# A change to a kernel

A Trainium2 kernel in Tile. Each change is traced through the code before it is run; then its result is given, and at the end why.

## The inputs

From the reference program:

~~~python
D_MODEL = 2048
BATCH = 1
SEQ = 256
DEPTH = 1
MIX_W = D_MODEL
DN_HEADS = 8
DN_HEAD_DIM = MIX_W // (2 * DN_HEADS)
DN_W = DN_HEADS * DN_HEAD_DIM
SB_HEADS = 8
SB_HEAD_DIM = MIX_W // (2 * SB_HEADS)
SB_W = SB_HEADS * SB_HEAD_DIM
CONV_K = 4
DN_CHUNK = 64
SB_BLOCK = 128
D_FF = ((8 * D_MODEL // 3 + 255) // 256) * 256
PLE_DIM = 256
RMS_EPS = 1e-6
L2_EPS = 1e-6
IN_SIZES = (DN_W, DN_W, DN_W, DN_W, DN_HEADS, DN_HEADS, SB_W, SB_W, SB_W)
IN_COLS = sum(IN_SIZES)
IN_SPLITS = tuple(int(s) for s in np.cumsum(IN_SIZES)[:-1])
kernel_name = "hybrid_deltanet_stickbreaking_macaron_block"
_drawn_inputs = setup_inputs
def setup_inputs(seed: int = 0) -> dict:
    key = jax.random.key(seed)
    ks = jax.random.split(key, 24)
    f32 = jnp.float32
    nrm = lambda k, shape, fan_in: jax.random.normal(k, shape, f32) * (fan_in ** -0.5)
    gain = lambda k, shape: 1.0 + 0.02 * jax.random.normal(k, shape, f32)
    dt = jnp.exp(jax.random.uniform(ks[20], (DEPTH, DN_HEADS), f32, np.log(1e-3), np.log(1e-1)))
    return {
        "x": jax.random.normal(ks[0], (BATCH, SEQ, D_MODEL), f32),
        "p": jax.random.normal(ks[1], (DEPTH, BATCH, SEQ, PLE_DIM), f32),
        "ffn1_norm": gain(ks[2], (DEPTH, D_MODEL)),
        "ffn1_w_gu": nrm(ks[3], (DEPTH, D_MODEL, 2 * D_FF), D_MODEL),
        "ffn1_w_down": nrm(ks[4], (DEPTH, D_FF, D_MODEL), D_FF),
        "mix_norm": gain(ks[5], (DEPTH, D_MODEL)),
        "w_in": nrm(ks[6], (DEPTH, D_MODEL, IN_COLS), D_MODEL),
        "dn_conv": nrm(ks[7], (DEPTH, CONV_K, 3 * DN_W), CONV_K),
        "dn_a_log": jnp.log(jax.random.uniform(ks[8], (DEPTH, DN_HEADS), f32, 1.0, 16.0)),
        "dn_dt_bias": dt + jnp.log(-jnp.expm1(-dt)),
        "dn_out_norm": gain(ks[9], (DEPTH, DN_HEAD_DIM)),
        "w_out": nrm(ks[10], (DEPTH, MIX_W, D_MODEL), MIX_W),
        "ffn2_norm": gain(ks[11], (DEPTH, D_MODEL)),
        "ffn2_w_gu": nrm(ks[12], (DEPTH, D_MODEL, 2 * D_FF), D_MODEL),
        "ffn2_w_down": nrm(ks[13], (DEPTH, D_FF, D_MODEL), D_FF),
        "ple_norm": gain(ks[14], (DEPTH, D_MODEL)),
        "ple_w_gate": nrm(ks[15], (DEPTH, D_MODEL, D_MODEL), D_MODEL),
        "ple_w_proj": nrm(ks[16], (DEPTH, PLE_DIM, D_MODEL), PLE_DIM),
        "final_norm": gain(ks[17], (D_MODEL,)),
    }
def setup_inputs(seed=0):
    import zlib
    import numpy as np
    out = dict(_drawn_inputs(seed))
    spreads = {}
    factors = {'ffn1_norm': 6.215,
     'mix_norm': 3.966,
     'dn_out_norm': 22.244,
     'ffn2_norm': 22.129,
     'ple_norm': 200.0,
     'final_norm': 22.538,
     'ple_w_gate': 30.872,
     'p': 8.0,
     'ple_w_proj': 8.0}
    for name, (base, spread) in spreads.items():
        noise = np.random.default_rng([zlib.crc32(name.encode()), seed]).standard_normal(out[name].shape)
        drawn = base * np.exp(spread * noise) if base else spread * noise
        out[name] = __import__('jax').numpy.asarray(drawn.astype(out[name].dtype))
    for name, factor in factors.items():
        out[name] = (out[name] * factor).astype(out[name].dtype)
    return out
~~~

## The kernel

This version passes the check below. Parts that the changes do not touch are left out, as marked.

~~~python
from contextlib import ExitStack
import numpy as np
import concourse.bass as bass
import concourse.tile as tile
from concourse import mybir
from concourse._compat import with_exitstack
from concourse.masks import make_identity
F32 = mybir.dt.float32
F32R = mybir.dt.float32r
AF = mybir.ActivationFunctionType
ALU = mybir.AluOpType
AX = mybir.AxisListType
P = 128
T = 256
D = 2048
DFF = 5632
NB = 512
KD = D // P
KF = DFF // P
H = 8
LEAD = 2
PARTS = ((0, 3), (3, 7), (7, 11))
NS = 4
NS_DOWN = tuple(3 if i1 - i0 == 4 else 2 for i0, i1 in PARTS)
W_IN_ORDER = (2, 0, 4, 3, 1, 5, 8, 10, 12, 9, 11, 13, 6, 7)
NS_BEHIND = 2
NS_OUT = 2
PLAIN = {"1": 2, "2": 1}
EPS = 1e-6
QSCALE = P ** -0.5
@with_exitstack
def block_kernel(ctx, tc, a, out):
    nc = tc.nc
    PSUM = bass.MemoryType.PSUM
    cp = ctx.enter_context(tc.tile_pool(name="cp", bufs=1))
    wp = ctx.enter_context(tc.tile_pool(name="wp", bufs=1))
    act = ctx.enter_context(tc.tile_pool(name="act", bufs=1))
    sm = ctx.enter_context(tc.tile_pool(name="sm", bufs=1))
    ps = ctx.enter_context(tc.tile_pool(name="ps", bufs=1, space=PSUM))
    def mm_ps(name):
        return ps.tile([P, NB], F32, tag="mm", name=name, bufs=4)
    def mx_ps(name):
        return ps.tile([P, NB], F32, tag="mx", name=name, bufs=4)
    lanes = Lanes(4)
    dr = ctx.enter_context(tc.tile_pool(name="dr", bufs=1, space=bass.MemoryType.DRAM))
    def weight_pair(src, pool=wp, bufs=3, parts=1):
        raw = wp.tile([P, 2, NB], F32, tag="raw", name="raw", bufs=4)
        hi = pool.tile([P, 2, NB], F32R, tag="whi", name="whi", bufs=bufs)
        lo = pool.tile([P, 2, NB], F32R, tag="wlo", name="wlo", bufs=bufs)
        for i in range(parts):
            j = slice(2 * i // parts, 2 * (i + 1) // parts)
            nc.sync.dma_start(out=raw[:, j, :], in_=src[:, j, :])
        for i in range(parts):
            j = slice(2 * i // parts, 2 * (i + 1) // parts)
            nc.scalar.copy(hi[:, j, :], raw[:, j, :])
            nc.vector.tensor_tensor(out=lo[:, j, :], in0=raw[:, j, :], in1=hi[:, j, :], op=ALU.subtract)
        return hi, lo
    order, split, done = [], [], [0, 0]
    def next_weights():
# ... lines 60 to 72 left out
        return split.pop(0)[1]
    def accumulate(outs, xs, nk):
        for g in range(nk // 2):
            whi, wlo = next_weights()
# ... lines 77 to 85 left out
            lanes.step()
    def products(ps_t, t, xs, ws, n):
        for g, (whi, wlo) in enumerate(ws):
            for j in range(2):
                k = 2 * g + j
                xh, xl = xs(k)
                c = slice(t * P, (t + 1) * P)
                nc.tensor.matmul(ps_t, xh[:, c], whi[:, j, n], start=k == 0, stop=False)
                nc.tensor.matmul(ps_t, xh[:, c], wlo[:, j, n], start=False, stop=False)
                nc.tensor.matmul(ps_t, xl[:, c], whi[:, j, n], start=False, stop=k == 2 * len(ws) - 1)
    zero = act.tile([P, NB], F32, tag="junk", name="zero", bufs=1)
    nc.vector.memset(zero[:, 0:P], 0.0)
    idle = mx_ps("idle")
    for _ in range(10):
        nc.tensor.matmul(idle[:, 0:P], zero[:, 0:P], zero[:, 0:P], start=True, stop=True)
    fill = sm.tile([P, 64], F32, tag="fill", name="fill")
    nc.gpsimd.memset(fill, 0.0)
    gains = cp.tile([P, 4, KD], F32, tag="gains", name="gains")
    nc.scalar.dma_start(out=gains, in_=a["gains"])
    h = act.tile([P, 2, D], F32, tag="h", name="h")
    ident = cp.tile([P, P], F32, tag="ident", name="ident")
    make_identity(nc, ident)
    mhalf = cp.tile([P, 2 * H], F32, tag="mhalf", name="mhalf")
    nc.vector.memset(mhalf, -0.5)
    warm = cp.tile([P, 16], F32, tag="warm", name="warm")
    nc.scalar.copy(warm, mhalf)
    def new_nT():
        hi = [act.tile([P, 4, T], F32R, tag="nTh", name="nTh", bufs=4) for _ in range(4)]
        lo = [act.tile([P, 4, T], F32R, tag="nTl", name="nTl", bufs=4) for _ in range(4)]
        return hi, lo
    def picker(hi, lo):
        return lambda k: (hi[k // 4][:, k % 4, :], lo[k // 4][:, k % 4, :])
    def split_scaled(hi, lo, src, gain):
        nc.scalar.activation(hi, src, AF.Copy, scale=gain)
        nc.vector.scalar_tensor_tensor(out=lo, in0=src, scalar=gain, in1=hi.bitcast(F32),
                                       op0=ALU.mult, op1=ALU.subtract)
    def transposed(src, dst=None):
        scr = dr.tile([P, 2, 4, P], F32, tag="scr", name="scr", bufs=2)
        tmp = [act.tile([P, 4, P], F32, tag="nat", name="tb", bufs=4) for _ in range(2)]
# ... lines 125 to 131 left out
        if dst is None:
            dst = [act.tile([P, 4, P], F32, tag="nat", name="tT", bufs=4) for _ in range(2)]
# ... lines 134 to 142 left out
        return dst
    def norm_block_behind(nT, which, j, tmp):
        hi, lo = nT
        yield
        tT = tmp()
        yield from transposed(lambda t: h[:, t, block(j)], tT)
        for kk in range(4):
            split_scaled(*(n[j][:, kk, :].rearrange("p (t q y) -> p (t q) y", t=2, q=4) for n in (hi, lo)),
                         tT[:, :, :, 32 * kk:32 * kk + 32].rearrange("p t q y -> p (t q) y"),
                         gains[:, which, 4 * j + kk:4 * j + kk + 1])
            if kk == 1:
                yield
    def norm_block(nT, which, j, tmp, new=mx_ps):
        if j < 3:
            lanes.add(0, norm_block_behind(nT, which, j, tmp))
            return
        hi, lo = nT
        for kk in range(2):
            tr = new("tr_n")
            for q in range(2):
                k = 4 * j + 2 * kk + q
                for t in range(2):
                    nc.tensor.transpose(tr[:, q * T + t * P:q * T + (t + 1) * P],
                                        h[:, t, k * P:(k + 1) * P], ident)
            for q in range(2):
                k = 4 * j + 2 * kk + q
                split_scaled(hi[j][:, 2 * kk + q, :], lo[j][:, 2 * kk + q, :],
                             tr[:, q * T:(q + 1) * T], gains[:, which, k:k + 1])
    def sumsq(stat, t, c, col):
        n = c.stop - c.start
        junk = act.tile([P, NB], F32, tag="junk", name="junk", bufs=1)
        nc.scalar.activation(junk[:, 0:n], h[:, t, c], AF.Square, accum_out=stat[:, t, col:col + 1])
    def block(j):
        return slice(j * NB, (j + 1) * NB)
    def new_stat():
        st = sm.tile([P, 2, 5], F32, tag="stat", name="stat", bufs=2)
        nc.vector.memset(st, 0.0)
        return st
    def rstd(stat, t=None):
        st, n = (stat, 2) if t is None else (stat[:, t:t + 1, :], 1)
        r = sm.tile([P, n], F32, tag="rstd", name="rstd", bufs=2)
        nc.vector.tensor_reduce(out=r, in_=st, axis=AX.X, op=ALU.add)
        nc.vector.tensor_scalar(out=r, in0=r, scalar1=1.0 / D, scalar2=EPS, op0=ALU.mult, op1=ALU.add)
        r2 = sm.tile([P, n], F32, tag="rstd2", name="rstd2", bufs=2)
        nc.gpsimd.tensor_tensor(out=r2, in0=r, in1=mhalf[:, 0:n], op=ALU.pow)
        return r2
    current, sides = [None], {}
    class Group:
        def __init__(self, kind, part, src, quarters, ns, bank, nb=0):
            self.kind, self.part, self.src, self.ns, self.nb, self.bank = kind, part, src, ns, nb, bank
            self.quarters, self.raw, self.first = quarters, {}, False
            self.last = part == len(PARTS) - 1
            self.banks = self.follower = None
            self.plain = [(b, g) for b in range(2) for g in range(ns, len(src[0]))]
            if kind == "dn" and nb == 0:
                self.plain.sort(key=lambda x: x[1] >= len(src[0]) - 2)
            elif kind == "behind":
                self.plain.sort(key=lambda x: x[1] // 2)
            self.sums = self.all_sums()
        def new_banks(self):
            new = mx_ps if self.bank else mm_ps
            self.banks = [new(x) for x in (("d0", "d1") * 2 if self.kind == "dn" else ("g0", "g1", "u0", "u1"))]
        def load(self, j, b):
            self.raw[j, b] = raw = current[0].tile([P, NS, NB], F32, tag=self.home[j, b], name="R")[:, 0:self.ns]
            self.queue.dma_start(out=raw, in_=self.quarters[b][j])
        def loads(self, last=None):
            free = [last.home[q] for q in ((0, 1), (1, 0), (1, 1), (0, 0))] if last else ["R0", "R1", "R2", "R3"]
            self.queue = nc.gpsimd if last else nc.sync
            use = (0, 0), (0, 1), (1, 1), (1, 0)
            self.home = dict(zip(use, free))
            return [("load", lambda q=q: self.load(*q)) for q in use]
        def all_sums(self):
            fp = current[0]
            def halved(j, b):
                w = self.raw[j, b]
                hi = fp.tile([P, NS, NB], F32R, tag="shi", name="shi", bufs=2)[:, 0:self.ns]
                lo = fp.tile([P, NS, NB], F32R, tag="slo", name="slo", bufs=2)[:, 0:self.ns]
                keep(nc.scalar.copy(hi, w))
                nc.vector.tensor_tensor(out=lo, in0=w, in1=hi, op=ALU.subtract)
                return hi, lo
            def keep(ins):
                return tc.keep_in_program_order(ins) if self.first == "2" else ins
            def add(x, y):
                keep(nc.vector.tensor_tensor(out=self.raw[x], in0=self.raw[x], in1=self.raw[y], op=ALU.add))
            def add_loaded(x, y):
                if self.first:
                    return add(x, y)
                nc.gpsimd.dma_start(out=self.raw[x], in_=self.quarters[y[1]][y[0]], accum_op=ALU.add)
            for i, q in enumerate(((0, 0), (0, 0), (0, 0), (0, 1), (1, 0), (1, 1), (0, 0))):
                ws = halved(*q)
                if i == 0:
                    add((0, 0), (0, 1))
                    add_loaded((0, 1), (1, 1))
                elif i == 1:
                    add((0, 0), (1, 1))
                elif i == 2:
                    add_loaded((0, 0), (1, 0))
                yield ws
        def product(self, i):
# ... lines 242 to 252 left out
            def add(out, x, op):
                part = act.tile([P, NB], F32, tag="nat", name="part", bufs=4)
                nc.scalar.copy(part, x)
                nc.vector.tensor_tensor(out=out, in0=out, in1=part, op=op)
# ... lines 257 to 259 left out
            elif i == 3:
                add(c21, c22, ALU.subtract)
                add(c22, c12, ALU.add)
    def sources(name, blk):
        q, pairs = a[name + "q"][blk], a[name][blk]
        return [q[:, :, g, :].rearrange("j p n -> p j n") for g in range(q.shape[2])] + \
            [pairs[g] for g in range(pairs.shape[0])], q
    def plain(group, b, g, xs):
        whi, wlo = next_weights()
        for j in range(2):
            k = 2 * g + j
            xh, xl = xs(k)
            st, sp = not group.ns and k == 0, k == 2 * len(group.src[b]) - 1
            for t in range(2):
                c = slice(t * P, (t + 1) * P)
                o = group.banks[2 * b + t]
                nc.tensor.matmul(o, xh[:, c], whi[:, j, :], start=st, stop=False, skip_group_check=True)
                nc.tensor.matmul(o, xh[:, c], wlo[:, j, :], start=False, stop=False, skip_group_check=True)
                nc.tensor.matmul(o, xl[:, c], whi[:, j, :], start=False, stop=sp, skip_group_check=True)
        lanes.step()
    def plan(n):
        groups = []
        for p, (i0, i1) in enumerate(PARTS):
            for i in range(i0, i1):
                plain = PLAIN[n]
                if i < plain:
                    src = [([a[f"w_gu{n}0"][2 * i + b][g] for g in range(KD // 2)], None) for b in range(2)]
                else:
                    src = [sources("w_gu" + n, 2 * (i - plain) + b) for b in range(2)]
                groups.append(Group("gu", p, [x[0] for x in src], [x[1] for x in src], NS if i >= plain else 0,
                                    len(groups) % 2))
            for nb in (0, 2):
                src = [sources(f"w_down{n}{p}", nb + b) for b in range(2)]
                groups.append(Group("dn", p, [x[0] for x in src], [x[1] for x in src], NS_DOWN[p], len(groups) % 2, nb))
        if n == "2":
            src = [sources("w_behind", b) for b in range(2)]
            groups.append(Group("behind", len(PARTS), [x[0] for x in src], [x[1] for x in src], NS_BEHIND,
                                len(groups) % 2))
        if n == "1":
            groups[0].plain.sort(key=lambda x: x[1])
        made, carried = [], []
        for i, group in enumerate(groups):
            group.follower = follower = groups[i + 1] if i + 1 < len(groups) else None
            after = groups[i + 2] if i + 2 < len(groups) else None
            n_plain = len(group.plain)
            at, loads, carried = [], {0: carried}, []
            if follower is not None and follower.ns:
                first = 8 if not group.ns else 4 if follower.kind == "behind" else \
                    1 if group.kind == follower.kind else 2
                at = [min(first + j, n_plain - 1) for j in range(7)]
                if not group.ns:
                    follower.first = n
                    loads.setdefault(max(at[0] - 5, 0), []).extend(follower.loads())
                if after is not None and after.ns:
                    *three, last = after.loads(follower)
                    for x, one in zip((4, 5, 6), three):
                        loads.setdefault(at[x], []).append(one)
                    carried = [last]
            todo = []
            for j, (b, g) in enumerate(group.plain):
                todo.append(("plain", (b, g)))
                order.append(("pair", group.src[b][g]))
                if group.kind == "behind" and g == KD // 2 - 1:
                    order.append(("pair", a["w_pp"][b]))
                for x in range(7):
                    if at and at[x] == j:
                        todo.append(("seventh", x))
                        order.append(("sum", follower))
                order.extend(loads.get(j, []))
            made.append((group, todo))
        return made
    def plan_out():
        src = [[a["w_out0"][b][g] for g in range(KD // 2)] for b in range(2)]
        one = Group("wo", 0, src, [None] * 2, 0, 0)
        src = [sources("w_out", b) for b in range(2)]
        two = Group("wo", 0, [x[0] for x in src], [x[1] for x in src], NS_OUT, 1, 2)
        one.follower, two.first = two, "wo"
        made = []
        for group in (one, two):
            todo = []
            for j, (b, g) in enumerate(group.plain):
                todo.append(("plain", (b, g)))
                order.append(("pair", group.src[b][g]))
                if group is one and 8 <= j < 15:
                    todo.append(("seventh", j - 8))
                    order.append(("sum", two))
                if group is one and j == 3:
                    order.extend(two.loads())
            made.append((group, todo))
        return made
    ffn_plan = {"1": plan("1")}
    order += [("pair", a["w_in"][blk][g]) for blk in W_IN_ORDER for g in range(KD // 2)]
    out_plan = plan_out()
    ffn_plan["2"] = plan("2")
    order += [("pair", a["w_pg"][2][g]) for g in range(KD // 2)] + [("pair", a["w_pp"][2])]
    order.append(("pair", a["w_pp"][3]))
    def halves(kind, his, los, ns, wait=0):
        for _ in range(wait):
            yield
        fp = current[0]
        sh = fp.tile([P, NS, 2, 2, P], F32R, tag="Sh", name="Sh")
        sl = fp.tile([P, NS, 2, 2, P], F32R, tag="Sl", name="Sl")
        def side(i, g):
            if i in (0, 4, 6):
                k, t = 2 * (g % 2) + (i > 0), i // 6
                c = slice(t * P, (t + 1) * P)
                return his[g // 2][:, k, c], los[g // 2][:, k, c]
            j, t = {1: (1, 1), 2: (0, 0), 3: (0, 1), 5: (1, 0)}[i]
            return sh[:, g, j, t, :], sl[:, g, j, t, :]
        sides[kind] = side
        for g0 in range(0, ns, 2):
# ... lines 371 to 376 left out
            if n == 2:
                x = fp.tile([P, 2 * NB], F32, tag="sil", name="S")
            else:
                x = act.tile([P, NB], F32, tag="nat", name="S", bufs=4)
# ... lines 381 to 391 left out
    def ffn(n, nT, r, scale, next_norm, stat):
        xs = picker(*nT)
        late = callable(r)
        with tc.tile_pool(name="ffn", bufs=1) as fp:
            hTh, hTl = [], []
            def down_input(u, sil, th, tl, last):
# ... lines 398 to 402 left out
                tb = fp.tile([P, 4, 2, P], F32, tag="tT", name="tb")
# ... lines 404 to 408 left out
                scr = dr.tile([P, 4, 2, P], F32, tag="scr2", name="scr2", bufs=2)
# ... lines 410 to 412 left out
                tT = fp.tile([P, 4, 2, P], F32, tag="tT", name="tT")
# ... lines 414 to 423 left out
            def gated(g):
                sil = fp.tile([P, 2, NB], F32, tag="sil", name="sil")
                for t in range(2):
                    nc.scalar.activation(sil[:, t, :], g[t], AF.Silu, scale=r[:, t:t + 1])
                return sil
# ... lines 429 to 431 left out
            for group, todo in ffn_plan[n]:
# ... lines 433 to 446 left out
                for kind, one in todo:
# ... lines 448 to 450 left out
                    b, g = one
                    plain(group, b, g, (lambda k: picker(hTh, hTl)(4 * i0 + k)) if dn else xs)
                    if g < len(group.src[b]) - 1:
                        continue
                    outs = group.banks[2 * b:2 * b + 2]
                    if dn:
                        nb = group.nb + b
                        for t in range(2):
# ... lines 459 to 461 left out
                            if group.last:
                                sumsq(stat, t, block(nb), nb)
                        if group.last:
                            norm_block(nxt, next_norm, nb, lambda: fp.tile([P, 2, 4, P], F32, tag="tT", name="tT"),
                                       mm_ps if group.follower or n == "2" else mx_ps)
                            lanes.advance(0)
                    elif b == 0:
                        if not late:
                            sil = gated(outs)
                    else:
                        if late:
                            r = r()
                            sil = gated(group.banks[0:2])
                            late = False
                        th = fp.tile([P, 4, T], F32R, tag="hTh", name="hTh", bufs=max(i1 - i0 for i0, i1 in PARTS))
                        tl = fp.tile([P, 4, T], F32R, tag="hTl", name="hTl", bufs=max(i1 - i0 for i0, i1 in PARTS))
                        hTh.append(th)
                        hTl.append(tl)
                        i0, i1 = PARTS[group.part]
                        last = (3 if i1 - i0 == 4 else 2) if len(hTh) == i1 else 0
                        gen = down_input(outs, sil, th, tl, last)
# ... lines 483 to 488 left out
    nT = new_nT()
    def load_x(k0):
        xp = act.tile([P, 2, T], F32, tag="nat", name="xT", bufs=4)
        if k0 == 0:
            nc.sync.dma_start(out=xp[:, 0, :], in_=a["xT"][:, 0, :])
            nc.scalar.dma_start(out=xp[:, 1, :], in_=a["xT"][:, 1, :])
        else:
            nc.sync.dma_start(out=xp, in_=a["xT"][:, k0:k0 + 2, :])
        for k in (k0, k0 + 1):
            split_scaled(nT[0][k // 4][:, k % 4, :], nT[1][k // 4][:, k % 4, :], xp[:, k - k0, :],
                         gains[:, 0, k:k + 1])
    stat = new_stat()
    r_first = []
    def first_loads():
        todo = [(t, j) for t in range(2) for j in range(4)]
        xs_at = {2 * k - 1 if k < 4 else k + 3: 2 * k for k in range(1, KD // 2)}
        for i in range(1, 16):
# ... lines 506 to 510 left out
            if 7 <= i < 15:
                t, j = todo[i - 7]
                sumsq(stat, t, block(j), j)
            yield
        r_first.append(rstd(stat))
    load_x(0)
    lanes.add(0, first_loads())
    def r1():
        lanes.drain()
        return r_first[0]
    stat2 = new_stat()
    nT = ffn("1", nT, r1, 0.5, 1, stat2)
    stat = stat2
    r = rstd(stat)
    stat = new_stat()
    nT = mixer(tc, nc, a, act, mm_ps, mx_ps, accumulate, picker, new_nT, norm_block, sumsq, block, lanes, transposed,
               nT, r, h, stat, ident, mhalf, out_plan, plain, halves, current)
    r = rstd(stat)
    stat = new_stat()
    nT = ffn("2", nT, r, 0.5, 3, stat)
    r = rstd(stat)
    with tc.tile_pool(name="fin", bufs=1) as fp:
        fg = fp.tile([P, D], F32, tag="fg", name="fg")
        nc.scalar.dma_start(out=fg, in_=a["final_norm"].broadcast_to([P, D]))
        ph = fp.tile([P, 2, T], F32R, tag="ph", name="ph")
        pl = fp.tile([P, 2, T], F32R, tag="pl", name="pl")
        def split_p():
            pT = act.tile([P, 2, T], F32, tag="nat", name="pT", bufs=4)
            nc.sync.dma_start(out=pT, in_=a["pT"])
            for _ in range(3):
                yield
            nc.scalar.copy(ph, pT)
            nc.vector.tensor_tensor(out=pl, in0=pT, in1=ph, op=ALU.subtract)
        lanes.add(2, split_p())
        stat = new_stat()
        hf = fp.tile([P, 2, D], F32, tag="hf", name="hf")
        xs = picker(*nT)
        def gated(e, gt, c, t, col):
            n = c.stop - c.start
            s = act.tile([P, NB], F32, tag="nat", name="sg", bufs=4)[:, 0:n]
            nc.scalar.activation(s, gt, AF.Sigmoid, scale=r[:, t:t + 1])
            nc.vector.tensor_tensor(out=s, in0=e, in1=s, op=ALU.mult)
            nc.vector.tensor_tensor(out=h[:, t, c], in0=h[:, t, c], in1=s, op=ALU.add)
            sumsq(stat, t, c, col)
            nc.vector.tensor_tensor(out=hf[:, t, c], in0=h[:, t, c], in1=fg[:, c], op=ALU.mult)
        def embed(new):
            e = [new("e") for _ in range(2)]
            accumulate(e, lambda k: (ph[:, k, :], pl[:, k, :]), 2)
            return e
        group, todo = ffn_plan["2"][-1]
        for _, (nb, g) in todo:
# ... lines 562 to 588 left out
class Lanes:
    def __init__(self, n):
        self.q = [[] for _ in range(n)]
    def add(self, lane, gen):
        self.q[lane].append(gen)
    def advance(self, lane):
        if self.q[lane]:
            try:
                next(self.q[lane][0])
            except StopIteration:
                self.q[lane].pop(0)
    def step(self):
        for lane in range(len(self.q)):
            self.advance(lane)
    def finish(self, lane):
        while self.q[lane]:
            self.advance(lane)
    def drain(self):
        while any(self.q):
            self.step()
def mixer(tc, nc, a, act, mm_ps, mx_ps, accumulate, picker, new_nT, norm_block, sumsq, block, lanes, transposed,
          nT, r, h, stat, ident, mhalf, out_plan, plain, halves, current):
    xs = picker(*nT)
    C64 = P // 2
    CONV, CHAIN, STICK, SYSTEM = 0, 1, 2, 3
    blocks = list(W_IN_ORDER)
    with tc.tile_pool(name="mix", bufs=1) as mp, \
            tc.tile_pool(name="dram", bufs=1, space=bass.MemoryType.DRAM) as dp:
        one = mp.tile([P, 1], F32, tag="one", name="one")
        nc.gpsimd.memset(one, 1.0)
        tri = mp.tile([P, P], F32, tag="tri", name="tri")
# ... lines 620 to 623 left out
        conv = mp.tile([P, 3 * H, 4], F32, tag="conv", name="conv")
        nc.scalar.dma_start(out=conv, in_=a["conv"])
        onorm = mp.tile([P, P], F32, tag="onorm", name="onorm")
        nc.scalar.dma_start(out=onorm, in_=a["dn_out_norm"].broadcast_to([P, P]))
        alog = mp.tile([P, H], F32, tag="alog", name="alog")
        nc.scalar.dma_start(out=alog, in_=a["a_log"].broadcast_to([P, H]))
        dtb = mp.tile([P, H], F32, tag="dtb", name="dtb")
        nc.scalar.dma_start(out=dtb, in_=a["dt_bias"].broadcast_to([P, H]))
        Z = mp.tile([P, H, P], F32, tag="Z", name="Z")
        nc.gpsimd.memset(Z, 0.0)
        X = mp.tile([P, H, C64], F32, tag="X", name="X")
        nc.gpsimd.memset(X, 0.0)
        def natural(blk):
            assert blk == blocks.pop(0)
            o = [mm_ps("pj") for _ in range(2)]
            accumulate(o, xs, KD)
            return o
        def to_sbuf(o, dst=None):
            res = []
            for t in range(2):
                s = dst[t] if dst else act.tile([P, NB], F32, tag="nat", name="nat", bufs=4)
                nc.scalar.activation(s, o[t], AF.Copy, scale=r[:, t:t + 1])
                res.append(s)
            return res
        def transpose_pair(nat, pr):
            tr = mx_ps("tr_p")
            for q in range(2):
                for t in range(2):
                    nc.tensor.transpose(tr[:, q * T + t * P:q * T + (t + 1) * P],
                                        nat[t][:, (2 * pr + q) * P:(2 * pr + q + 1) * P], ident)
            return tr
        def transpose4(name, src):
            tr = mx_ps(name)
            for c in range(4):
                nc.tensor.transpose(tr[:, c * P:(c + 1) * P], src(c), ident)
            return tr
        def bc(x):
            return x.rearrange("p (c o) -> p c o", o=1).broadcast_to([P, 4, P])
        def v3(x):
            return x.rearrange("p (c e) -> p c e", c=4)
        def s2(name):
            return mp.tile([P, NB], F32, tag="s2", name=name, bufs=4)
        def w4(name, dt=F32):
            return mp.tile([P, 4 * T], dt, tag="w4", name=name, bufs=6)
        def small(name):
            return mp.tile([P, 2, H], F32, tag=name, name=name)
        xa, beta, nbeta, g, tmp = small("xa"), small("beta"), small("nbeta"), small("g"), small("tmp")
        sB, eG, eT = small("sB"), small("eG"), small("eT")
        cs = mp.tile([P, 3, 2, H], F32, tag="cs", name="cs")
        gc, g1, g2 = cs[:, 0], cs[:, 1], cs[:, 2]
        decayed = []
        def decay_and_beta():
            wab = mp.tile([P, KD, 16], F32, tag="sol", name="wabr")
# ... lines 677 to 679 left out
            wpads = [mp.tile([P, 4, P], F32R, tag="s2", name="wpad", bufs=4) for _ in range(2)]
            for wpad in wpads:
                nc.vector.memset(wpad.bitcast(F32), 0.0)
            abT_ps = mx_ps("abT")
            for n in range(KD // 4 + 1):
                for k in range(max(4 * n - 4, 0), 4 * n):
                    xh, xl = xs(k)
                    w = wpads[k // 4 % 2][:, k % 4, :]
                    nc.tensor.matmul(abT_ps[:, 0:T], w, xh, start=k == 0, stop=False)
                    nc.tensor.matmul(abT_ps[:, 0:T], w, xl, start=False, stop=k == KD - 1)
                if n < KD // 4:
                    w, ws = wpads[n % 2], wab[:, 4 * n:4 * n + 4, :]
                    nc.scalar.copy(w[:, :, 0:16], ws)
                    nc.vector.tensor_tensor(out=w[:, :, 32:48], in0=ws, in1=w[:, :, 0:16].bitcast(F32),
                                            op=ALU.subtract)
                yield
                if n < KD // 4:
                    yield
            abT = s2("abT")[0:48, 0:T]
# ... lines 699 to 703 left out
            ab = mp.tile([P, 2, 16], F32, tag="ab", name="ab")
# ... lines 705 to 714 left out
            ea = mp.tile([P, H], F32, tag="ea", name="ea")
# ... lines 716 to 741 left out
        fill = mp.tile([P, 88], F32, tag="fill", name="fill")
        nc.gpsimd.memset(fill, 0.0)
        knq = [[mp.tile([P, 4, 2, P], F32, tag="kq", name="knq", bufs=4) for _ in range(2)] for _ in range(2)]
        kdec = [mp.tile([P, NB], F32, tag="kd", name="kdec", bufs=2) for _ in range(2)]
        vn_ = [w4("v").rearrange("p (t x) -> p t x", t=2) for _ in range(2)]
        rq = [mp.tile([P, 8], F32, tag="rq", name="rq", bufs=2) for _ in range(2)]
        ready = [0, 0]
        def rnorm(tr, ss, t):
            for c in range(4):
                junk = act.tile([P, NB], F32, tag="junk", name="junk", bufs=1)
                nc.scalar.activation(junk[:, 0:P], tr[:, c * P:(c + 1) * P], AF.Square,
                                     accum_out=ss[:, t * 4 + c:t * 4 + c + 1])
        def inv_sqrt(ss, dst):
            nc.vector.tensor_scalar(out=dst, in0=ss, scalar1=EPS, scalar2=None, op0=ALU.add)
            nc.gpsimd.tensor_tensor(out=dst, in0=dst, in1=mhalf[:, 0:8], op=ALU.pow)
        def conv_silu(nat, part, hg):
            y = mp.tile([P, 4 * T + P], F32, tag="cT", name="cT", bufs=4)[:, 0:4 * T]
            trp = [transpose_pair(nat, pr) for pr in range(2)]
            for pr in range(2):
                for q in range(2):
                    c = 2 * pr + q
                    x = trp[pr][:, q * T:(q + 1) * T]
                    yc = y[:, c * T:(c + 1) * T]
                    w = conv[:, part * H + hg * 4 + c, :]
                    nc.scalar.activation(yc, x, AF.Copy, scale=w[:, 3:4])
                    for s in (1, 2, 3):
                        nc.vector.scalar_tensor_tensor(out=yc[:, s:], in0=x[:, 0:T - s], scalar=w[:, 3 - s:4 - s],
                                                       in1=yc[:, s:], op0=ALU.mult, op1=ALU.add)
                    yield
            if part == 0:
                yv = y.rearrange("p (c t x) -> p c t x", c=4, t=2)
                for t in range(2):
                    nc.scalar.activation(knq[hg][t][:, :, 1, :], yv[:, :, t, :], AF.Silu)
                src = lambda c, t: knq[hg][t][:, c, 1, :]
            else:
                nc.scalar.activation(y, y, AF.Silu)
                src = lambda c, t: y[:, c * T + t * P:c * T + (t + 1) * P]
            yield
            if (part, hg) == (1, 0):
                yield
            trs = [transpose4("tr_b", lambda c: src(c, t)) for t in range(2)]
            if part == 2:
                for t in range(2):
                    nc.scalar.copy(vn_[hg][:, t], trs[t])
            else:
                ss = mp.tile([P, 8], F32, tag="ss", name="ss", bufs=2)
                for t in range(2):
                    rnorm(trs[t], ss, t)
                if part == 0:
                    inv_sqrt(ss, rq[hg])
                else:
                    inv_sqrt(ss, ss)
                    yield
                    yield
                    kns = [kdec[hg], s2("kn1")]
                    for t in range(2):
                        tc.keep_in_program_order(
                            nc.vector.tensor_tensor(out=v3(kns[t]), in0=v3(trs[t]), in1=bc(ss[:, t * 4:t * 4 + 4]),
                                                    op=ALU.mult))
                    yield
                    yield
                    for t in range(2):
                        tr = transpose4("tr_kn", lambda c: kns[t][:, c * P:(c + 1) * P])
                        nc.scalar.copy(knq[hg][t][:, :, 0, :], v3(tr))
            ready[hg] += 1
            yield
        def dn_block(part, hg):
            nat = to_sbuf(natural(2 * part + hg))
            lanes.add(CONV, conv_silu(nat, part, hg))
        o_nat = [mp.tile([P, 2, NB], F32, tag="onat", name="onat", bufs=2) for _ in range(2)]
        systems, solved, chain_done = {}, [False, False], [False, False]
        def system(hg):
            hs = slice(hg * 4, hg * 4 + 4)
            kq = knq[hg]
            while not decayed:
                yield
            dec = w4("dec").rearrange("p (t c i) -> p t c i", t=2, c=4)
            for t in range(2):
                gb = transpose4("gb", lambda c: gc[:, t, hg * 4 + c:hg * 4 + c + 1].broadcast_to([P, P]))
                for b, s in ((0, gc), (C64, sB)):
                    nc.vector.tensor_tensor(out=dec[:, t, :, b:b + C64], in0=v3(gb)[:, :, b:b + C64],
                                            in1=bc(s[:, t, hs])[:, :, 0:C64], op=ALU.subtract)
                nc.gpsimd.affine_select(out=dec[:, t], in_=dec[:, t], pattern=[[0, 4], [1, P]],
                                        compare_op=ALU.is_ge, fill=-1e30, base=0, channel_multiplier=-1)
                nc.scalar.activation(dec[:, t], dec[:, t], AF.Exp)
            yield
            yield
            while ready[hg] < 3:
                yield
            nc.vector.tensor_tensor(out=v3(kdec[hg]), in0=v3(kdec[hg]), in1=bc(eT[:, 0, hs]), op=ALU.mult)
            AT = w4("AT").rearrange("p (t c i) -> p t c i", t=2, c=4)
            for t in range(2):
                for pr in range(2):
                    kk = mx_ps("kk").rearrange("p (c w i) -> p c w i", c=2, w=2)
                    for q in range(2):
                        c = 2 * pr + q
                        nc.tensor.matmul(kk[:, q], kq[t][:, c, 0, :], kq[t][:, c], start=True, stop=True)
                    nc.vector.tensor_tensor(out=AT[:, t, 2 * pr:2 * pr + 2], in0=kk[:, :, 1, :],
                                            in1=dec[:, t, 2 * pr:2 * pr + 2], op=ALU.mult)
                    for q in range(2):
                        c = 2 * pr + q
                        nc.vector.scalar_tensor_tensor(out=dec[:, t, c], in0=kk[:, q, 0, :],
                                                       scalar=nbeta[:, t, hg * 4 + c:hg * 4 + c + 1], in1=dec[:, t, c],
                                                       op0=ALU.mult, op1=ALU.mult)
                yield
            N = dec.rearrange("p t c i -> p (t c) i")
            sc = dp.tile([H, 4, 32, 32], F32, tag="sc", name="sc", bufs=2)
            for b in range(4):
                nc.sync.dma_start(out=sc[:, b].rearrange("x j i -> j x i"),
                                  in_=N[32 * b:32 * b + 32, :, 32 * b:32 * b + 32])
            while hg and not solved[0]:
                yield
            L = mp.tile([P, 4 * T], F32, tag="lt", name="L")
            nc.sync.dma_start(out=L, in_=sc.rearrange("x b j i -> (x b) (j i)")
                              .rearrange("q (o n) -> q o n", o=1).broadcast_to([32, 4, 1024]))
            sol = mp.tile([P, 8, 32], F32, tag="sol", name="sol")
            nc.sync.dma_start(out=sol, in_=a["eye32"].rearrange("(o g) n -> o g n", o=1).broadcast_to([32, 4, 256]))
            for _ in range(5):
                yield
            systems[hg] = AT, N, L, sol
        def chain(hg):
# ... lines 863 to 869 left out
            for i in range(1, 32):
                pm = mp.tile([P, 8, 32], F32, tag="pm", name="pm")
# ... lines 872 to 876 left out
            sc2 = dp.tile([H, 4, 32, 32], F32, tag="sc2", name="sc2", bufs=2)
# ... lines 878 to 918 left out
            def each(pst, lhs, rhs):
                for c in range(4):
                    cc = slice(c * P, (c + 1) * P)
                    nc.tensor.matmul(pst[:, cc], lhs(c), rhs[:, cc], start=True, stop=True)
# ... lines 923 to 929 left out
            S = s2("S")
# ... lines 931 to 937 left out
            R = s2("R")
# ... lines 939 to 952 left out
            coef = mp.tile([P, 8], F32, tag="coef", name="coef", bufs=2)
# ... lines 954 to 971 left out
        sb_ready = [0, 0]
        def sb_transposed(nat, dst, part, hg):
            if part == 0:
                parts = yield from transposed(lambda t: nat[t])
                qv = dst.rearrange("p (c t q y) -> p t q c y", c=4, t=2, q=4)
                for t in range(2):
                    nc.scalar.copy(qv[:, t], parts[t].rearrange("p q (c y) -> p q c y", c=4))
            else:
                yield from transposed(lambda t: nat[t], dst.rearrange("p (t q x) -> p t q x", t=2, q=4))
            sb_ready[hg] += 1
        def sb_block(part, hg):
            full = mp.tile([P, 4 * T], F32, tag="sb", name="sb", bufs=6)
            o = natural(8 + 2 * part + hg)
            (sq, sk, sv)[part].append(full)
            if part < 2:
                lanes.add(CONV, sb_transposed(to_sbuf(o), full, part, hg))
            else:
                to_sbuf(o, [full[:, t * NB:(t + 1) * NB] for t in range(2)])
                sb_ready[hg] += 1
        sbT = ([], [])
        def stick_a(hd):
# ... lines 993 to 998 left out
            st = mp.tile([P, 3, P + T], F32, tag="cT", name="st", bufs=4)
# ... lines 1000 to 1013 left out
        def stick_b(st):
            at = mx_ps("at")
            for b in range(3):
                nc.tensor.transpose(at[:, b * P:(b + 1) * P], st[:, 0, b * P:(b + 1) * P], ident)
            nc.scalar.copy(st[:, 1], at[:, 0:P + T])
        def stick_c(hd, st):
            hg, c = hd // 4, hd % 4
            aT = st[:, 1]
            o = mx_ps("so")
            nc.tensor.matmul(o[:, 0:T], sv[hg][:, c * P:(c + 1) * P], aT[:, 0:T], start=True, stop=False)
            nc.tensor.matmul(o[:, P:T], sv[hg][:, NB + c * P:NB + (c + 1) * P], aT[:, T:T + P], start=False, stop=True)
            hi, lo = sbT[0][hg][:, c, :], sbT[1][hg][:, c, :]
            nc.scalar.copy(hi, o[:, 0:T])
            nc.vector.tensor_tensor(out=lo, in0=o[:, 0:T], in1=hi, op=ALU.subtract)
        def stick():
            while not chain_done[0] or 1 not in systems:
                yield
            for part in range(2):
                sbT[part].append(mp.tile([P, 4, T], F32R, tag="kq", name="sbT", bufs=4))
# ... lines 1033 to 1046 left out
        def gate(y, hg):
# ... lines 1048 to 1051 left out
            yT = mp.tile([P, 4 * T + P], F32, tag="cT", name="yT", bufs=4)[:, 0:4 * T] \
                .rearrange("p (t q x) -> p t q x", t=2, q=4)
            yield from transposed(lambda t: y[t], yT)
            if hg == 0:
                th, tl = (mp.tile([P, 4 * T], F32R, tag="sb", name="dnT", bufs=6)
                          .rearrange("p (c x) -> p c x", c=4) for _ in range(2))
            else:
                th, tl = (mp.tile([P, 4, T], F32R, tag="kq", name="dnT", bufs=4) for _ in range(2))
            for t in range(2):
# ... lines 1061 to 1063 left out
                nc.vector.tensor_tensor(out=lo, in0=tv, in1=hi, op=ALU.subtract)
            dnT[0].append(th)
            dnT[1].append(tl)
        lanes.add(CHAIN, decay_and_beta())
        for hg in range(2):
            for part in (1, 0, 2):
                dn_block(part, hg)
            lanes.add(SYSTEM, system(hg))
            lanes.add(CHAIN, chain(hg))
        lanes.add(STICK, stick())
        for hg in range(2):
            for part in range(3):
                sb_block(part, hg)
        for hg in range(2):
            zp = natural(6 + hg)
            y = [act.tile([P, NB], F32, tag="nat", name="zg", bufs=4) for _ in range(2)]
            for t in range(2):
# ... lines 1081 to 1083 left out
        def pick(k):
            oT, hg = ((dnT, 0), (sbT, 0), (sbT, 1), (dnT, 1))[k // 4]
            while len(oT[0]) <= hg or oT is sbT and lanes.q[STICK]:
                lanes.step()
            return oT[0][hg][:, k % 4, :], oT[1][hg][:, k % 4, :]
        class Borrowed:
            n = 0
            def tile(self, shape, dt, tag, name, bufs=None):
                if tag == "sil":
                    return mp.tile([P, 4 * T + P], dt, tag="cT", name=name, bufs=4)[:, 0:2 * NB]
                if tag in ("Sh", "Sl"):
                    return mp.tile([P, 4 * T], dt, tag="sb", name=name, bufs=6) \
                        .rearrange("p (g j t y) -> p g j t y", g=2, j=2, t=2)
                if tag == "shi":
                    x = mp.tile([P, 2, NB], dt, tag="onat", name=name, bufs=2)
                elif tag == "slo":
                    self.n += 1
                    x = mp.tile([P, 2, NB], dt, tag="lt" if self.n % 2 else "Z", name=name)
                else:
                    x = w4(name, dt).rearrange("p (g n) -> p g n", g=2)
                return x
        current[0] = Borrowed()
        pick(0)
        lanes.add(CHAIN, halves("wo", dnT[0][0:1], dnT[1][0:1], NS_OUT))
        for group, todo in out_plan:
            if group.banks is None:
                group.new_banks()
            for kind, one in todo:
# ... lines 1112 to 1123 left out
                norm_block(nxt, 2, nb, lambda: mp.tile([P, 4 * T + P], F32, tag="cT", name="tT", bufs=4)[:, 0:4 * T]
                           .rearrange("p (t q x) -> p t q x", t=2, q=4))
    return nxt
def _blocks(w, cols=NB):
    k, n = w.shape
    return np.ascontiguousarray(w.reshape(k // 256, 2, P, n // cols, cols).transpose(3, 0, 2, 1, 4))
def _parted(m, name, b, ns):
    m[name + "q"] = np.ascontiguousarray(b[:, :ns].transpose(0, 3, 2, 1, 4))
    m[name] = np.ascontiguousarray(b[:, ns:])
def _layout(i):
# ... lines 1134 to 1136 left out
    m["x"] = np.ascontiguousarray(x)
    m["xT"] = np.ascontiguousarray(x.T.reshape(KD, P, T).transpose(1, 0, 2))
    gains = np.stack([f["ffn1_norm"][0], f["mix_norm"][0], f["ffn2_norm"][0], f["ple_norm"][0]])
    m["gains"] = np.ascontiguousarray(gains.reshape(4, KD, P).transpose(2, 0, 1))
    for n in "12":
        b = _blocks(f[f"ffn{n}_w_gu"][0])
        nb = DFF // NB
        b = np.stack([b[:nb], b[nb:]], axis=1).reshape(b.shape)
        m[f"w_gu{n}0"] = np.ascontiguousarray(b[:2 * PLAIN[n]])
        _parted(m, f"w_gu{n}", b[2 * PLAIN[n]:], NS)
        b = _blocks(f[f"ffn{n}_w_down"][0])
        for p, (i0, i1) in enumerate(PARTS):
            _parted(m, f"w_down{n}{p}", b[:, 2 * i0:2 * i1], NS_DOWN[p])
    _parted(m, "w_behind", _blocks(f["ple_w_gate"][0])[0:2], NS_BEHIND)
    w = f["w_in"][0]
    m["w_in"] = _blocks(np.concatenate([w[:, :4096], w[:, 4112:]], axis=1))
    m["w_ab"] = np.ascontiguousarray(w[:, 4096:4112].reshape(KD, P, 16).transpose(1, 0, 2))
    m["conv"] = np.ascontiguousarray(f["dn_conv"][0].reshape(4, 3 * H, P).transpose(2, 1, 0))
    m["a_log"] = np.ascontiguousarray(f["dn_a_log"].reshape(1, H))
    m["dt_bias"] = np.ascontiguousarray(f["dn_dt_bias"].reshape(1, H))
    m["dn_out_norm"] = np.ascontiguousarray(f["dn_out_norm"].reshape(1, P))
    wo = f["w_out"][0]
    b = _blocks(np.concatenate([wo[:512], wo[1024:], wo[512:1024]], axis=0))
    m["w_out0"] = np.ascontiguousarray(b[0:2])
    _parted(m, "w_out", b[2:4], NS_OUT)
    m["eye32"] = np.eye(32, dtype=np.float32).reshape(4, 256)
    m["w_pg"] = _blocks(f["ple_w_gate"][0])
    m["w_pp"] = np.ascontiguousarray(_blocks(f["ple_w_proj"][0])[:, 0])
    m["pT"] = np.ascontiguousarray(f["p"][0, 0].T.reshape(2, P, T).transpose(1, 0, 2))
    m["final_norm"] = np.ascontiguousarray(f["final_norm"].reshape(1, D))
    return m
def kernel(**inputs):
# ... lines 1169 to 1172 left out
    for name, v in _layout(inputs).items():
        arrays[f"in_{name}"] = v
        aps[name] = nc.dram_tensor(f"in_{name}", v.shape, mybir.dt.from_np(v.dtype), kind="ExternalInput").ap()
    out = nc.dram_tensor("out_dram", (T, D), F32, kind="ExternalOutput").ap()
# ... lines 1177 to 1181 left out
~~~

## The check

Each version is built for the chip and then run in the instruction-level simulator with its race detector on. The run must end, and the outputs must be finite and agree with the reference within bounds. A version can fail by a data race, a semaphore race, a deadlock, NaN or inf, wrong values, a read of memory that it has not written, or a refusal by the build. The simulator fills memory that was never written with NaN and refuses most reads of bytes that still belong to an earlier tile. Tile gives a tile its slot at its first write; tiles of one tag take their slots in the order in which the code first writes them, while other ready work may be reordered; a deadlock over slots is found when the kernel is built.

## Change 1, to the kernel above

~~~diff
--- before.py
+++ after.py
@@ -197,7 +197,7 @@
             if kind == "dn" and nb == 0:
                 self.plain.sort(key=lambda x: x[1] >= len(src[0]) - 2)
             elif kind == "behind":
-                self.plain.sort(key=lambda x: x[1] // 2)
+                self.plain.sort(key=lambda x: (x[1] >= 4, x[0]))
             self.sums = self.all_sums()
         def new_banks(self):
             new = mx_ps if self.bank else mm_ps
@@ -291,10 +291,8 @@
             for nb in (0, 2):
                 src = [sources(f"w_down{n}{p}", nb + b) for b in range(2)]
                 groups.append(Group("dn", p, [x[0] for x in src], [x[1] for x in src], NS_DOWN[p], len(groups) % 2, nb))
-        if n == "2":
-            src = [sources("w_behind", b) for b in range(2)]
-            groups.append(Group("behind", len(PARTS), [x[0] for x in src], [x[1] for x in src], NS_BEHIND,
-                                len(groups) % 2))
+        src = [sources("w_behind" + n, b) for b in range(2)]
+        groups.append(Group("behind", len(PARTS), [x[0] for x in src], [x[1] for x in src], NS_BEHIND, len(groups) % 2))
         if n == "1":
             groups[0].plain.sort(key=lambda x: x[1])
         made, carried = [], []
@@ -319,7 +317,7 @@
             for j, (b, g) in enumerate(group.plain):
                 todo.append(("plain", (b, g)))
                 order.append(("pair", group.src[b][g]))
-                if group.kind == "behind" and g == KD // 2 - 1:
+                if group.kind == "behind" and n == "2" and g == KD // 2 - 1:
                     order.append(("pair", a["w_pp"][b]))
                 for x in range(7):
                     if at and at[x] == j:
@@ -348,7 +346,7 @@
             made.append((group, todo))
         return made
     ffn_plan = {"1": plan("1")}
-    order += [("pair", a["w_in"][blk][g]) for blk in W_IN_ORDER for g in range(KD // 2)]
+    order += [("pair", a["w_in"][blk][g]) for blk in W_IN_ORDER[2:] for g in range(KD // 2)]
     out_plan = plan_out()
     ffn_plan["2"] = plan("2")
     order += [("pair", a["w_pg"][2][g]) for g in range(KD // 2)] + [("pair", a["w_pp"][2])]
@@ -463,7 +461,7 @@
                                 sumsq(stat, t, block(nb), nb)
                         if group.last:
                             norm_block(nxt, next_norm, nb, lambda: fp.tile([P, 2, 4, P], F32, tag="tT", name="tT"),
-                                       mm_ps if group.follower or n == "2" else mx_ps)
+                                       mm_ps)
                             lanes.advance(0)
                     elif b == 0:
                         if not late:
@@ -524,7 +522,8 @@
     r = rstd(stat)
     stat = new_stat()
     nT = mixer(tc, nc, a, act, mm_ps, mx_ps, accumulate, picker, new_nT, norm_block, sumsq, block, lanes, transposed,
-               nT, r, h, stat, ident, mhalf, out_plan, plain, halves, current)
+               nT, r, h, stat, ident, mhalf, out_plan, plain, halves, current,
+               ffn_plan["1"][-1])
     r = rstd(stat)
     stat = new_stat()
     nT = ffn("2", nT, r, 0.5, 3, stat)
@@ -607,7 +606,7 @@
         while any(self.q):
             self.step()
 def mixer(tc, nc, a, act, mm_ps, mx_ps, accumulate, picker, new_nT, norm_block, sumsq, block, lanes, transposed,
-          nT, r, h, stat, ident, mhalf, out_plan, plain, halves, current):
+          nT, r, h, stat, ident, mhalf, out_plan, plain, halves, current, in_first):
     xs = picker(*nT)
     C64 = P // 2
     CONV, CHAIN, STICK, SYSTEM = 0, 1, 2, 3
@@ -680,7 +679,7 @@
             wpads = [mp.tile([P, 4, P], F32R, tag="s2", name="wpad", bufs=4) for _ in range(2)]
             for wpad in wpads:
                 nc.vector.memset(wpad.bitcast(F32), 0.0)
-            abT_ps = mx_ps("abT")
+            abT_ps = mm_ps("abT")
             for n in range(KD // 4 + 1):
                 for k in range(max(4 * n - 4, 0), 4 * n):
                     xh, xl = xs(k)
@@ -805,8 +804,8 @@
                         nc.scalar.copy(knq[hg][t][:, :, 0, :], v3(tr))
             ready[hg] += 1
             yield
-        def dn_block(part, hg):
-            nat = to_sbuf(natural(2 * part + hg))
+        def dn_block(part, hg, o=None):
+            nat = to_sbuf(o or natural(2 * part + hg))
             lanes.add(CONV, conv_silu(nat, part, hg))
         o_nat = [mp.tile([P, 2, NB], F32, tag="onat", name="onat", bufs=2) for _ in range(2)]
         systems, solved, chain_done = {}, [False, False], [False, False]
@@ -1065,8 +1064,14 @@
             dnT[0].append(th)
             dnT[1].append(tl)
         lanes.add(CHAIN, decay_and_beta())
+        group, todo = in_first
+        for _, (b, kp) in todo:
+            plain(group, b, kp, xs)
+            if kp == KD // 2 - 1:
+                blk = blocks.pop(0)
+                dn_block(blk // 2, blk % 2, group.banks[2 * b:2 * b + 2])
         for hg in range(2):
-            for part in (1, 0, 2):
+            for part in ((1, 0, 2) if hg else (2,)):
                 dn_block(part, hg)
             lanes.add(SYSTEM, system(hg))
             lanes.add(CHAIN, chain(hg))
@@ -1147,9 +1152,10 @@
         b = _blocks(f[f"ffn{n}_w_down"][0])
         for p, (i0, i1) in enumerate(PARTS):
             _parted(m, f"w_down{n}{p}", b[:, 2 * i0:2 * i1], NS_DOWN[p])
-    _parted(m, "w_behind", _blocks(f["ple_w_gate"][0])[0:2], NS_BEHIND)
+    _parted(m, "w_behind2", _blocks(f["ple_w_gate"][0])[0:2], NS_BEHIND)
     w = f["w_in"][0]
     m["w_in"] = _blocks(np.concatenate([w[:, :4096], w[:, 4112:]], axis=1))
+    _parted(m, "w_behind1", m["w_in"][list(W_IN_ORDER[0:2])], NS_BEHIND)
     m["w_ab"] = np.ascontiguousarray(w[:, 4096:4112].reshape(KD, P, 16).transpose(1, 0, 2))
     m["conv"] = np.ascontiguousarray(f["dn_conv"][0].reshape(4, 3 * H, P).transpose(2, 1, 0))
     m["a_log"] = np.ascontiguousarray(f["dn_a_log"].reshape(1, H))
~~~

### Trace

1. The hunks, in order:
 - The "behind" sort key becomes `(x[1] >= 4, x[0])`.
 - `plan` builds a "behind" group for n = "1" too, from `w_behind1`.
 - The `w_pp` pairs enter `order` only for n "2".
 - `order` takes `W_IN_ORDER[2:]`.
 - `norm_block` in `ffn` always gets `mm_ps`.
 - `mixer` receives `ffn_plan["1"][-1]` as `in_first`.
 - `abT` moves from tag mx to tag mm.
 - `dn_block` takes ready banks.
 - A new loop in `mixer` runs the plain products of two projection blocks, and the hg 0 loop keeps only part 2.
 - `_layout` renames `w_behind` to `w_behind2` and adds `w_behind1`.

2. Sort key. With `NS_BEHIND = 2`, `plain` holds g = 2..7 for b = 0, 1, twelve entries. The new order is b0 g2,3; b1 g2,3; b0 g4..7; b1 g4..7. Block b = 0 ends at index 7 and b = 1 at index 11. Each bank pair still takes g in ascending order and ends with `k == 2 * len(group.src[b]) - 1` = 15. In n = "2" `plan` emits `todo` and `order` from one loop, so the `w_pp` pairs follow the g = 7 entries at indices 7 and 11. The final-stage loop consuming them is left out (562 to 588). In print it iterates the same `todo`, and the pair still follows g = 7 of its b.

3. Does group numbering give n = "1" the right banks? Parts give 3+2, 4+2 and 4+2 groups, seventeen in all, for either n. The last dn group is index 16, bank 0 (mm); behind is index 17, bank 1 (mx). This matches n = "2", so `norm_block` for j = 3, emitted in group 16, must avoid mx, held by the four behind banks; `mm_ps` does that. Its mm tiles wait only for down banks whose output is already evicted.

4. Sums of the new follower. Group 16 has 2·(8−3) = 10 plain entries. `first` is 4, so `at` = 4,5,6,7,8,9,9 and all seven products fall inside group 16, before the ffn pool closes. Three quarter loads are placed by group 15 as `after`, and the fourth is carried to index 0 of group 16. Behind itself has no follower, so it carries nothing out. How ffn skips the behind group, and where it adds `halves`, is in lines left out (433 to 450, 483 to 488); printed lines show only that the plan list has the same shape as n = "2".

5. Do weight names and order agree? `sources("w_behind" + n, b)` reads `w_behind1q` and `w_behind1`. `m["w_in"]` is [14, 8, 128, 2, 512]; indexing by [2, 0] gives two blocks, and `_parted` splits them at 2. They are blocks 2 and 0, matching the two pops of `blocks`. Pop 2 gives `dn_block(1, 0)`, pop 0 gives `dn_block(0, 0)`. Then part 2, hg 0 asks for `natural(4)`, and `blocks.pop(0)` is 4. For hg 1 the requests are 3, 1, 5, as in `W_IN_ORDER`. `order` continues with `W_IN_ORDER[2:]`, so no pair is taken twice. `w_behind2` serves n = "2", so no reader of the old name is printed.

6. Is nT complete before the new loop reads it? Index 0 reads k = 4..7 (block 1), index 4 reads block 2, and index 6 block 3. Block 3 is written directly by `norm_block`. Block 2 is queued on lane 0 behind block 1 when b = 0 of group 16 ends; the lane then gets an advance, five steps with b = 1, another advance, and four steps at behind indices 0 to 3, eleven before index 4, of which block 1's generator takes the first five. The yields inside `transposed` are left out. The deleted first `natural(2)` also reached block 2 at its fifth pair after four steps, so the deadline is no earlier. Block 1 is queued a whole group before. The new sort does move block 3 from index 8 to 6, but block 3 never goes through a lane.

7. Can the banks jam? mx has four slots, all held by behind through index 7.
 - `decay_and_beta`: after two yields ahead of the loop, steps come in pairs for n = 0..3 and one for n = 4, so the lines after the loop run first on step 12, index 11. Until then its only PSUM tile is `abT`, now mm. This holds one of four mm slots beside no open group.
 - After index 7, `dn_block` copies banks 0 and 1 through `to_sbuf`, freeing two slots. `conv_silu` joins CONV, and its `tr_p` pair at index 8 takes them.
 - Do mx tiles of decay's unseen tail starve? Slots become free from `tr_p`, released by the four convolution trips on indices 8 to 11, and from banks 2 and 3. Those trips need `y` and `conv`, no further mx tile. Banks 2 and 3 need only weights and nT, and are copied out after index 11. No slot holder waits on a later mx tile, and Tile may run other ready work meanwhile.

8. Tags nat and s2. The b = 0 block writes two `nat` tiles, read by the first convolution step; b = 1 writes two more. `natural(4)` gives eight steps, in which the first generator ends its remaining eight (Silu, the extra yield, transposes, two waits, `kn`, transposes, stop). Part 2's `nat` pair reuses the b = 0 slots, and blk 3's pair reuses b = 1's, read once the second generator starts during `natural(3)`. For s2: two `wpad` tiles, `abT` at step 12, and `kn1` near the ninth convolution step (index 16 counted on). Four slots cover this.

9. Is accumulation in the behind banks disturbed? `plain` passes `st` false because `group.ns` is 2, so it adds to what the sevenths wrote. The Trainium skill's PSUM page says a start matmul clears the bits of its whole bank for the quadrants written. `abT` starts with `start=k == 0` in an mm bank, and the transposes write other tiles, so no live behind bank is cleared. Product flags are in left-out lines 242 to 259, reached identically by n = "2".

10. Names in `mixer`: the loop uses `b`, `kp`, `group`, `todo`, `blk`. The tile `g` read by closures is not rebound, which `kp` ensures. `o or natural(...)` receives a non-empty list. `plain` and `blocks` exist before the loop. `to_sbuf` scales by `r`, from `rstd(stat)` before `mixer`, and the behind sums use unscaled nT, so the scaling is applied once.

11. Accuracy: blocks 2 and 0 now go through the seven-product form on k = 0..3 only, with split hi/lo operands. Both feed normalised q and k. No large cancellation is visible.

12. Weighing: no certain fault appears. The riskiest access is the mx demand of convolution and decay while behind banks are open, closed by `to_sbuf(o or natural(...))` at index 7, before `tr_p`, and by `abT_ps = mm_ps("abT")`. Residual doubt sits in the unseen ffn lines that treat the behind group. The forecast is a pass.

Verdict before the run: it passes the check (chance of passing: 79 in 100).

### Result

The version passed the check. It also gave the right result on a Trainium2 chip.

## Why change 1 passed

A near version deadlocked:

~~~text
DeadlockException: Deadlock detected!
Tile stat_15126 (needed by I-15127, InstMemset from kernel.py::179) is waiting for a slot of tag 'stat' (without tag= or offset=, a tile's tag is its name) of pool 'sm' (bufs=2); all of that tag's slots are held by stat_5590, stat_9731.
Tile tb_7443 (needed by I-7445, InstStreamTranspose from kernel.py::126) is waiting for a slot of tag 'nat' of pool 'act' (bufs=4); all of that tag's slots are held by nat_7111, nat_7113, nat_7387, nat_7389.
Tile pj_7910 (needed by I-7918, InstMatmult from kernel.py::83) is waiting for a slot of tag 'mm' of pool 'ps' (bufs=4); all of that tag's slots are held by pj_7392, pj_7393, pj_7650, pj_7651.
[cut]
~~~

From that version to this one:

~~~diff
--- before.py
+++ after.py
@@ -198,5 +198,5 @@
                 self.plain.sort(key=lambda x: x[1] >= len(src[0]) - 2)
             elif kind == "behind":
-                self.plain.sort(key=lambda x: x[1] // 2)
+                self.plain.sort(key=lambda x: (x[1] >= 4, x[0]))
             self.sums = self.all_sums()
         def new_banks(self):
~~~

The place that could most easily break is tag `nat`, four slots, when the `sb_block` calls begin. `sb_transposed` for block 8 needs two `tb` slots while block 8's own two `nat` tiles stay held until it reads them. Its `tb` tiles must therefore be first written before `to_sbuf` writes block 10's pair.

The CONV lane is a queue. Counting yields and the closing stop, the six `conv_silu` generators take 12 + 7 + 7 + 11 + 7 + 7 = 51 advances, so `sb_transposed` starts on advance 52. From the `natural` calls for 4, 3, 1, 5, 8 and 10 come 48 steps. The key `(x[1] >= 4, x[0])` ends b = 0 at index 7, which leaves indices 8 to 11: 4 + 48 = 52, just in time. The near key `x[1] // 2` ends b = 0 at index 9 and gives 2 + 48 = 50.

The message fits: `tb_7443` waits while `nat_7111`, `nat_7113`, `nat_7387` and `nat_7389` hold all slots, likely blocks 8 and 10. The `pj` and `stat` lines likely follow from that stall. The kernel before the change gave 8 + 48 = 56 steps. The rule comes from the code and the message. The inside of `transposed` is partly left out.

The trace in hindsight. No printed step decided it: the outcome was forecast, but the place that could have broken was not examined. Step 8 followed `nat` only as far as block 3's pair, never to blocks 8 and 10, where the margin is 52 of 52 advances. Step 12 named "the mx demand of convolution and decay" as the riskiest access; the printed part of the near version's message, which is cut, names `nat`, `mm` and `stat`, not `mx`.

False in step 6: "Index 0 reads k = 4..7"; index 0 is g = 2, so k = 4 and 5, and index 1 reads 6 and 7.

Steps 2, 4, 6, 7 and 9 touch left-out lines. The pass settles the doubt about how `ffn` treats the behind group, and that no deadlock over mx arises.

To carry over. When a change moves where a queued generator is added, count its lane's advances against the available steps up to the later generators that need extra slots of a tag whose slots their own inputs hold. Here the sort key alone decided whether `tb` or the next `nat` pair came first.
